# A change to a kernel

A Trainium2 kernel in Tile. Each change is traced through the code before it is run; then its result is given, and at the end why.

## The inputs

From the reference program:

~~~python
D_MODEL = 1024
BATCH = 1
SEQ = 1024
DEPTH = 2
CHUNK = 64
Q_BLOCK = 128
A_HEADS = 8
A_HEAD_DIM = 64
A_WIDTH = A_HEADS * A_HEAD_DIM
IDX_HEADS = 8
IDX_DIM = 64
TOPK_MAX = 256
B_WIDTH = 512
B_GROUPS = 8
SHORT_CONV = 3
C_WIDTH = 512
POOL_WINDOWS = (2, 4, 8, 16)
C_GROUPS = len(POOL_WINDOWS)
C_GROUP_DIM = C_WIDTH // C_GROUPS
D_HEADS = 8
D_NOPE = 64
D_ROPE = 32
D_V = 64
Q_LORA = 384
KV_LORA = 256
ROPE_BASE = 10000.0
D_FF = 2816
FFN_CONV = 3
LN_EPS = 1e-5
RMS_EPS = 1e-6
DN_ALPHA = (2 * DEPTH) ** 0.25
DN_BETA = (8 * DEPTH) ** -0.25
NEG = -1e30
EVEN_SIZES = (A_WIDTH, A_WIDTH, A_WIDTH, IDX_HEADS * IDX_DIM, IDX_DIM, IDX_HEADS,
              B_WIDTH, B_WIDTH, B_WIDTH)
EVEN_IN = sum(EVEN_SIZES)
EVEN_OUT = A_WIDTH + B_WIDTH
ODD_SIZES = (C_WIDTH, Q_LORA, KV_LORA, D_ROPE)
ODD_IN = sum(ODD_SIZES)
ODD_OUT = C_WIDTH + D_HEADS * D_V
N_EVEN = (DEPTH + 1) // 2
N_ODD = DEPTH // 2
kernel_name = "hybrid_streaming_dsa_shortconv_pool_mla"
~~~

The reference program's inputs, by name, type and shape:

~~~text
x: float32 [1, 1024, 1024]
c: float32 [1, 1024]
ada_w: float32 [2, 1024, 6144]
ada_b: float32 [2, 6144]
ln_mix_g: float32 [2, 1024]
ln_mix_b: float32 [2, 1024]
ln_ffn_g: float32 [2, 1024]
ln_ffn_b: float32 [2, 1024]
ev_w_in: float32 [1, 1024, 3656]
ev_conv_w: float32 [1, 3, 512]
ev_w_out: float32 [1, 1024, 1024]
od_w_in: float32 [1, 1024, 1184]
pool_w: float32 [1, 4, 128, 128]
pool_scale: float32 [1, 512]
q_norm_g: float32 [1, 384]
w_uq: float32 [1, 384, 768]
kv_norm_g: float32 [1, 256]
w_ukv: float32 [1, 256, 1024]
od_w_out: float32 [1, 1024, 1024]
ffn_w_up: float32 [2, 1024, 5632]
ffn_conv_w: float32 [2, 3, 5632]
ffn_w_down: float32 [2, 2816, 1024]
~~~

## The kernel

This version passes the check below. Parts that the changes do not touch are left out, as marked.

~~~python
import numpy as np
from contextlib import ExitStack
from copy import copy
from itertools import chain
import concourse.bass as bass
import concourse.tile as tile
from concourse import mybir
from concourse._compat import with_exitstack
F32 = mybir.dt.float32
F32R = mybir.dt.float32r
I32 = mybir.dt.int32
BF16 = mybir.dt.bfloat16
# ... lines 13 to 15 left out
PSUM = bass.MemoryType.PSUM
P = 128
D = 1024
S = 1024
KD = D // P
# ... lines 21 to 26 left out
LN_EPS = 1e-5
# ... lines 28 to 30 left out
LOWEST = -3e38
# ... lines 32 to 58 left out
def _chan(v):
    v = np.asarray(v)
    return np.ascontiguousarray(v.reshape(-1, P).T)
def layout(inp):
    a = {}
    inp = {k: np.asarray(v) for k, v in inp.items()}
    a["xT"] = np.ascontiguousarray(inp["x"][0].T).reshape(KD, P, S)
    a["cT"] = _chan(inp["c"][0])
    a["ada_w"] = np.ascontiguousarray(
        inp["ada_w"].reshape(DEPTH, D, 6, KD, P).transpose(0, 2, 3, 4, 1)
    )
    a["c_row"] = np.ascontiguousarray(np.broadcast_to(inp["c"], (P, D)))
    a["ada_0"] = np.ascontiguousarray(
        inp["ada_w"][0, :, : 2 * D].reshape(KD, P, 2, KD, P).transpose(3, 1, 0, 2, 4)
# ... lines 73 to 171 left out
    a["c_qs"] = np.ascontiguousarray(
        np.repeat((64 ** -0.5 / slopes).reshape(4, 2), 64, axis=1).T.astype(f)
# ... lines 174 to 187 left out
    a["c_mask"] = mk.reshape(32, 2 * S)
    return a
@with_exitstack
def trunk(ctx, tc, t, out):
    nc = tc.nc
    V, A, G, T = nc.vector, nc.scalar, nc.gpsimd, nc.tensor
    def pool(name, bufs=1, side="left", space=None):
        if space is not None:
            return tc.tile_pool(name=name, bufs=bufs, space=space, reuse_waits="tile")
        return tc.tile_pool(name=name, bufs=bufs, side=side, reuse_waits="tile")
    cpool = ctx.enter_context(pool("const"))
    wpool = ctx.enter_context(pool("w", bufs=3))
    mm = ctx.enter_context(pool("mm", bufs=4, space=PSUM))
    dram = ctx.enter_context(tc.tile_pool(name="dram", bufs=1, space=bass.MemoryType.DRAM))
    ctx.enter_context(tc.manual_schedule(engines={mybir.EngineType.PE}))
    clock = [0.0]
    later = []
    def spend(us):
        clock[0] += us
    def defer(delay, fn):
        later.append((clock[0] + delay, len(later), fn))
        later.sort(key=lambda e: e[0])
    def tick():
        while later and later[0][0] <= clock[0]:
            later.pop(0)[2]()
    def drain():
        while later:
            later.pop(0)[2]()
    def load(dst, src, eng=None):
        (eng or nc.sync).dma_start(dst, src)
    def const(name, shape, dt=F32, src=None):
        c = cpool.tile(shape, dt, name=name)
        load(c, t[src or name])
        return c
    def bank(name):
        return mm.tile([P, HALF], F32, tag="mm", name=name)
    aux = [None]
    def bank2(name):
        return aux[0].tile([P, S], F32, tag="s", name=name)
    def bank_aux(name):
        return aux[0].tile([P, HALF], F32, tag="aux", name=name)
    def half(hf):
        return slice(hf * HALF, (hf + 1) * HALF)
    def split(hi, lo, src, lo_eng="dve"):
        A.copy(hi, src)
        (V if lo_eng == "dve" else G).tensor_tensor(lo, src, hi.bitcast(F32), ALU.subtract)
    def fetch(src, name):
        raw = wpool.tile([P, 1024], F32, tag="raw", name=f"raw_{name}", bufs=2)
        load(raw[:, : src.shape[-1]], src)
        return raw
    def divide(raw, n, name, lo_eng="dve"):
        hi = wpool.tile([P, 1024], F32R, tag="whi", name=f"whi_{name}")
        lo = wpool.tile([P, 1024], F32R, tag="wlo", name=f"wlo_{name}")
        split(hi[:, :n], lo[:, :n], raw[:, :n], lo_eng=lo_eng)
        return hi[:, :n], lo[:, :n]
    def weights(src, name, lo_eng="dve"):
        raw = fetch(src, name)
        with tc.high_priority(offset=AHEAD):
            return divide(raw, src.shape[-1], name, lo_eng)
    def mm3(ps, w, x, start, stop, more=False):
        (wh, wl), (xh, xl) = w, x
        T.matmul(ps, lhsT=wh, rhs=xh, start=start, stop=False, skip_group_check=more)
        T.matmul(ps, lhsT=wh, rhs=xl, start=False, stop=False, skip_group_check=more)
        T.matmul(ps, lhsT=wl, rhs=xh, start=False, stop=stop, skip_group_check=more)
        spend(3 * max(ps.shape[-1], 60) / 2400.0)
    def project(ps, w, m, xs, stop=True):
        n = len(xs)
        for k in range(n):
            o = slice(k * m, (k + 1) * m)
            mm3(ps, (w[0][:, o], w[1][:, o]), xs[k], k == 0, stop and k == n - 1)
        tick()
    ident = const("ident", [P, P], src="c_id")
    ones = wpool.tile([P, 1024], F32, tag="raw", name="ones", bufs=2)[:, :2]
    V.memset(ones, 1.0)
    ones_r = cpool.tile([P, 2], F32R, name="ones_r")
    V.tensor_copy(ones_r, ones)
    cT = wpool.tile([P, 1024], F32, tag="raw", name="cT", bufs=2)[:, :KD]
    load(cT, t["cT"])
    ln = const("ln", [P, 8 * DEPTH * 4])
    cond = cpool.tile([P, KD], F32, name="cond")
# ... lines 268 to 273 stand in the diff
    def columns(hi, lo, n):
        ps = bank("cs")
        for j in range(n):
            for x in (hi, lo):
                T.matmul(
                    ps[:, 2 * j : 2 * j + 2],
                    lhsT=x[:, j * P : (j + 1) * P],
                    rhs=ones_r,
                    start=x is hi,
                    stop=x is lo,
                )
        spend(0.06 * n)
        return ps[:, : 2 * n].rearrange("p (a b) -> p a b", b=2)[:, :, 0]
    def bias_of(l, p):
        b = p.tile([P, 6, KD], F32, name=f"ada_b{l}", bufs=1)
        load(b, t["ada_b"][:, l * 48 : l * 48 + 48].rearrange("p (a b) -> p a b", b=KD))
        return b
    def set_mod(l, part, c, ps, bias):
        m_ = mod[l][:, part, c]
        V.tensor_tensor(m_, ps, bias[:, part, c], ALU.add)
        if part % 3:
            V.tensor_scalar(m_, m_, 1.0, None, ALU.add)
    class Modulation:
        def __init__(self, tp, bp, l, parts, n, bufs, cond=None, raws=()):
            self.bp, self.bias = bp, bias_of(l, bp)
            self.tp, self.l, self.n, self.bufs, self.raws = tp, l, n, bufs, raws
            self.todo = [(part, j) for part in parts for j in range(KD)]
            if cond is None:
                self.cond = tp.tile([P, D], F32, tag="cond", name=f"cond_row{l}", bufs=1)
                load(self.cond, t["c_row"])
                A.activation(self.cond, self.cond, AF.Silu)
            else:
                self.cond = cond
                load(raws[0], t["c_row"])
                A.activation(self.cond, raws[0], AF.Silu)
            self.done = 0
        def step(self):
            if self.done == len(self.todo):
                return
            part, j = self.todo[self.done]
            l, n = self.l, self.n
            if j == 0:
                self.acc = self.bp.tile([P, KD, D // n], F32, tag="mod_acc", name="mod_acc", bufs=2)
            for e in range(D // n):
                o = slice(e * n, (e + 1) * n)
                if self.raws:
                    raw = self.raws[(self.done + 1) % len(self.raws)]
                else:
                    raw = self.tp.tile([P, n], F32, tag="mod_raw", name="mod_raw", bufs=self.bufs)
                load(raw, t["ada_w"][l, part, j][:, o])
                V.tensor_tensor_reduce(
                    out=raw, in0=raw, in1=self.cond[:, o], scale=1.0, scalar=0.0,
                    op0=ALU.mult, op1=ALU.add, accum_out=self.acc[:, j, e : e + 1],
                )
            self.done += 1
            if j == KD - 1:
                a = self.acc
                for e in range(1, D // n):
                    V.tensor_tensor(a[:, :, 0], a[:, :, 0], a[:, :, e], ALU.add)
                set_mod(l, part, slice(0, KD), a[:, :, 0], self.bias)
    def lnp(which, l):
        o = (which * DEPTH + l) * 8
        return ln[:, o : o + 8]
    def affine(name, l, mix, ml, mp):
        g, b = (lnp(0, l), lnp(1, l)) if mix else (lnp(2, l), lnp(3, l))
        f = cpool.tile([P, 4, KD], F32, tag="affine", name=name, bufs=2)
        V.tensor_scalar(f[:, 0], g, ALPHA, None, ALU.mult)
        V.tensor_scalar(f[:, 1], b, ALPHA, None, ALU.mult)
        V.tensor_tensor(f[:, 2], g, mod[ml][:, mp + 1], ALU.mult)
        V.tensor_tensor(f[:, 3], b, mod[ml][:, mp + 1], ALU.mult)
        V.tensor_tensor(f[:, 3], f[:, 3], mod[ml][:, mp], ALU.add)
        return f
    xa_dram = dram.tile([2, KD, P, HALF], F32, name="xa_dram")
    class Stream:
        def __init__(self, name, norm=True):
            self.s = ExitStack()
            hp = self.s.enter_context(pool(f"h_{name}", side="right"))
            self.t = [hp.tile([P, 2, KD, HALF], F32R, name=f"h_{name}_{i}") for i in range(2)]
            self.name, self.n = name, ExitStack()
            if norm:
                self.r = self.n.enter_context(pool(f"r_{name}", bufs=10, side="right"))
                self.open_norm("0")
        def open_norm(self, e):
            self.tmp = self.n.enter_context(pool(f"ln{e}_{self.name}", bufs=2, side="right"))
            self.ones = self.tmp.tile([P, P], F32, tag="ones", name="ones_d", bufs=1)
            V.memset(self.ones, 1.0 / D)
        def open_rows(self):
            self.rows = self.n.enter_context(pool(f"rows_{self.name}", side="right"))
            self.left = {F32: [], F32R: []}
            self.order = ["u0", "rawg", "cond", "u0", "mod_raw", "rawg", "u1", "u1"]
        def row(self, tag, name, dt=F32):
            if tag == "mod_raw":
                return [self.rows.tile([P, HALF], dt, tag=tag, name=name, bufs=2) for _ in "01"]
            w = S + 2 if tag[0] == "u" else S
            x = self.rows.tile([P, w], dt, tag=tag, name=name, bufs=1 if tag == "cond" else 2)
            return [x[:, half(e)] for e in range(2)]
        def spare(self, name, dt=F32):
            if not self.left[dt]:
                self.left[dt] = self.row(self.order[0], name, dt)
                self.order.append(self.order.pop(0))
            return self.left[dt].pop(0)
        def xs(self, hf):
            return [(self.t[hf][:, 0, k], self.t[hf][:, 1, k]) for k in range(KD)]
        def close_norm(self):
            self.n.close()
        def close(self):
            self.n.close()
            self.s.close()
    SQUARES = [(f"sq{e}", "ln_sq", 1) for e in range(2)] + [
        (tag, "ln_sq") for tag in ("sq", "sq", "xo", "xo", "h32", "h32")
    ]
    class Norm:
        def __init__(self, st, hf, gate, first=False, r=None, acc=None):
            self.st, self.hf, self.gate, self.first = st, hf, gate, first
            self.r = r or [None] * KD
            self.c, self.end = slice(0, HALF), False
            self.acc = self.tile("acc", "ln_acc") if acc is None else acc
        def part(self, c):
            nm = copy(self)
            nm.c = c
            nm.r = [x[:, c] for x in self.r]
            nm.acc = nm.tile("acc", "ln_acc")
            return nm
        def tile(self, tag, name, bufs=None):
            n = self.c.stop - self.c.start
            return self.st.tmp.tile([P, HALF], F32, tag=tag, name=name, bufs=bufs)[:, :n]
        def residual(self, dt, ps):
            xa = self.st.tmp.tile([P, HALF], F32, tag="xa", name="xa")
            if self.first:
                load(xa, t["xT"][dt, :, half(self.hf)])
                G.tensor_scalar(xa, xa, ALPHA, 0.0, ALU.mult, ALU.add)
            else:
                load(xa, xa_dram[self.hf, dt])
            self.r[dt] = self.st.r.tile([P, HALF], F32, tag="r", name="r")
            self.gated(dt, ps, xa)
        def more(self, dt, ps):
            self.gated(dt, ps, self.r[dt])
        def gated(self, dt, ps, x):
            with tc.high_priority(offset=AHEAD):
                V.scalar_tensor_tensor(
                    self.r[dt], ps, self.gate[:, dt : dt + 1], x, ALU.mult, ALU.add
                )
        def add(self, n, order=range(KD)):
            r = self.r[order[n]]
            if n:
                eng = V if self.end and n >= KD - 1 else G
                with tc.high_priority(offset=AHEAD):
                    eng.tensor_tensor(self.acc, self.r[order[0]] if n == 1 else self.acc, r, ALU.add)
        def finish(self, f, h, dst=None, keep=False, delays=(3.0, 9.0)):
            self.f, self.h, self.dst, self.keep, self.delays = f, h, dst, keep, delays
            defer(delays[0], self.mean)
        def mean(self):
            r = self.r
            mean = bank_aux("ln_mean")[:, : self.c.stop - self.c.start]
            T.matmul(mean, lhsT=self.st.ones, rhs=self.acc, start=True, stop=True)
            spend(0.85)
            if self.end:
                self.sq = []
                with tc.high_priority(offset=AHEAD):
                    for dt in range(KD):
                        V.tensor_tensor(r[dt], r[dt], mean, ALU.subtract)
                        self.sq.append(self.tile(*SQUARES[dt]))
                        A.activation(self.sq[dt], r[dt], AF.Square)
                self.var()
                return
            acc = [self.tile(f"sq{e}", "ln_sq", 1) for e in range(2)]
            with tc.high_priority(offset=2 * AHEAD):
                for dt in range(KD):
                    V.tensor_tensor(r[dt], r[dt], mean, ALU.subtract)
                    e = dt % 2
                    if dt < 2:
                        A.activation(acc[e], r[dt], AF.Square)
                    else:
                        sq = self.tile("sq", "sq")
                        A.activation(sq, r[dt], AF.Square)
                        (G if e else V).tensor_tensor(acc[e], acc[e], sq, ALU.add)
            self.sq = acc
# ... lines 451 to 470 stand in the diff
                        xo, r[dt], f[:, 0, dt : dt + 1], f[:, 1, dt : dt + 1], ALU.mult, ALU.add
                    )
                else:
                    A.activation(
                        xo, r[dt], AF.Identity, bias=f[:, 1, dt : dt + 1],
                        scale=f[:, 0, dt : dt + 1],
                    )
                if self.h is None:
                    load(self.dst[dt, :, half(hf)][:, self.c], xo)
                    continue
                load(xa_dram[hf, dt], xo)
                h32 = r[dt] if self.keep else self.tile("h32", "h32")
                G.tensor_scalar(
                    h32, r[dt], f[:, 2, dt : dt + 1], f[:, 3, dt : dt + 1], ALU.mult, ALU.add
                )
                split(self.h.t[hf][:, 0, dt], self.h.t[hf][:, 1, dt], h32)
    class Early:
        def __init__(self, wsrc, k0, gate, first, ysplit, pool):
            self.pool = pool
            self.wsrc, self.k0, self.gate, self.first, self.ysplit = wsrc, k0, gate, first, ysplit
            self.steps = [(0, dt) for dt in range(KD)]
            self.loaded, self.ready = [], []
        def fetch(self):
            if not self.steps:
                return
            hf, dt = self.steps.pop(0)
            raw = self.pool.tile([P, 1024], F32, tag="raw", name=f"raw_{self.wsrc}_e", bufs=2)
            load(raw[:, :HALF], t[self.wsrc][dt][:, self.k0 * P : (self.k0 + 4) * P])
            load(raw[:, HALF:], t["xT"][dt, :, half(hf)] if self.first else xa_dram[hf, dt])
            self.loaded.append((hf, dt, raw))
        def prepare(self):
            if not self.loaded:
                return
            hf, dt, raw = self.loaded.pop(0)
            hi = wpool.tile([P, 1024], F32R, tag="whi", name=f"whi_{self.wsrc}_e")
            lo = wpool.tile([P, 1024], F32R, tag="wlo", name=f"wlo_{self.wsrc}_e")
            split(hi[:, :HALF], lo[:, :HALF], raw[:, :HALF])
            if self.first:
                G.tensor_scalar(raw[:, HALF:], raw[:, HALF:], ALPHA, 0.0, ALU.mult, ALU.add)
            self.ready.append((hf, dt, raw, hi, lo))
        def product(self):
            if self.ready:
                hf, dt, raw, hi, lo = self.ready[0]
                self.ps = bank("early")
                project(self.ps, (hi, lo), P, self.xs)
        def store(self):
            if self.ready:
                hf, dt, raw, hi, lo = self.ready.pop(0)
                xa, ps = raw[:, HALF:], self.ps
                V.scalar_tensor_tensor(xa, ps, self.gate[:, dt : dt + 1], xa, ALU.mult, ALU.add)
                load(xa_dram[hf, dt], xa)
        def stages(self):
            self.fetch()
            yield
            yield
            while self.loaded or self.ready:
                if self.loaded[0][1] == 0:
                    self.xs = []
                    yield from self.ysplit(self.loaded[0][0], self.xs)
                self.prepare()
                self.fetch()
                yield
                yield
                self.product()
                yield
                self.store()
                yield
    def out_proj(st, wsrc, k0, ysplit, gate, f, first):
        for hf in range(2):
            ks = range(8) if hf else range(k0, k0 + 4)
            xs = ysplit(hf, ks)
            nm = Norm(st, hf, gate, first and hf)
            held = []
            for dt in range(KD):
                src = t[wsrc][dt][:, ks[0] * P : (ks[-1] + 1) * P]
                w = weights(src, f"{wsrc}_{hf}_{dt}", lo_eng="pool" if hf else "dve")
                ps = bank("oproj")
                if hf == 0 and dt < 2:
                    project(ps, w, P, xs[:-1], stop=False)
                    held.append((dt, ps, w))
# ... lines 551 to 555 left out
                for e, ps, w in held:
                    if w is not None:
                        o = slice((len(xs) - 1) * P, len(xs) * P)
# ... lines 559 to 563 left out
    class Ffn:
# ... lines 565 to 586 left out
        def activate(self, pr, hf, us):
            y = []
            for n, (c, u) in enumerate(zip((pr, NPAIR + pr), us)):
                y.append(self.cv.tile([P, HALF], F32, tag=f"cv{n}", name="cv"))
                A.activation(y[n], u[:, 0:HALF], AF.Copy, scale=self.taps[:, c, 0:1])
                for k in (1, 2):
                    V.scalar_tensor_tensor(
                        y[n], u[:, k : k + HALF], self.taps[:, c, k : k + 1], y[n],
                        ALU.mult, ALU.add,
                    )
            A.activation(y[1], y[1], AF.Silu)
            V.tensor_tensor(y[0], y[0], y[1], ALU.mult)
# ... lines 599 to 638 left out
        def part(self, ps, w, xs, ks):
            for n, k in enumerate(ks):
                o = slice(k * P, (k + 1) * P)
# ... lines 642 to 646 left out
        def sums(self):
            st = self.st
            self.t1 = []
            for k in range(4):
# ... lines 651 to 653 left out
                G.tensor_tensor(b11, b[:, 0, k], b[:, 1, k], ALU.add)
                G.tensor_tensor(b21, b[:, 0, k + 4], b[:, 1, k + 4], ALU.add)
                t1 = st.tmp.tile([P, HALF], F32, tag=("xa", "acc")[k // 2], name="t1")
# ... lines 657 to 659 left out
                G.tensor_tensor(b21, b21, b22, ALU.subtract)
# ... lines 661 to 694 left out
        def prepare(self, n, name):
# ... lines 696 to 703 left out
            c0, c1 = slice(0, m), slice(m, 2 * m)
            with tc.high_priority(offset=AHEAD):
                s1, s2 = (tmp.tile([P, HALF], F32, tag="s", name="s", bufs=2)[:, :m] for _ in "12")
                G.tensor_tensor(s1, g[:, c0], g[:, c1], ALU.add)
                G.tensor_tensor(s2, s1, v[:, c0], ALU.subtract)
# ... lines 709 to 713 left out
                G.tensor_tensor(g[:, c0], v[:, c0], g[:, c0], ALU.subtract)
                G.tensor_tensor(v[:, c1], v[:, c1], s2, ALU.subtract)
# ... lines 716 to 720 left out
        def product(self, ps, w, b, start):
            n = len(b)
            for k in range(n):
                o = slice(k * P, (k + 1) * P)
# ... lines 725 to 729 left out
        def strassen(self):
# ... lines 731 to 734 left out
            first, second = slice(2, HALF + 2), slice(HALF + 2, S + 2)
# ... lines 736 to 820 left out
        def inputs(self, k, raw):
# ... lines 822 to 824 left out
            with tc.high_priority(offset=AHEAD):
                for n in range(4):
                    load(raw[n], self.z[len(REST) + k + n // 2 * 8, :, half(n % 2)])
                G.tensor_tensor(raw[1], raw[3], raw[1], ALU.subtract)
        def operands(self, k, which=slice(0, 7)):
            b11, t3, b21, b22 = self.raws[k]
            src = {"b11": b11, "b21": b21, "b22": b22, "t2": b11, "t1": b22, "t3": t3, "t4": b21}
            with tc.high_priority(offset=AHEAD):
                for e in SETS[which]:
                    x = self.at[k][e]
                    split(x[:, 0], x[:, 1], src[e], "pool" if e in POOLED[k] else "dve")
                    if e == "b11":
                        G.tensor_tensor(b11, t3, b11, ALU.add)
                    elif e == "b22":
                        G.tensor_tensor(b22, b22, b11, ALU.subtract)
                        G.tensor_tensor(b21, b21, b11, ALU.subtract)
# ... lines 841 to 844 left out
        def add(self, hf, dt, ps):
            r = self.res[hf][dt]
            with tc.high_priority(offset=2 * AHEAD):
                V.scalar_tensor_tensor(r, ps, self.gate[:, dt : dt + 1], r, ALU.mult, ALU.add)
        def down(self):
# ... lines 850 to 879 left out
            for n, (d, ks) in enumerate(UNITS):
# ... lines 881 to 884 left out
                if new:
                    self.operands(new, slice(0, 5))
# ... lines 887 to 902 left out
                if new:
                    self.operands(new, slice(5, 7))
# ... lines 905 to 923 left out
        def sum(self, n):
            if n == 0:
                acc = self.cv.tile([P, HALF], F32, tag="cv0", name="ln_acc")
                self.nm = Norm(self.st, 0, self.gate, r=self.res[0], acc=acc)
# ... lines 928 to 943 left out
        def left_weights(self, n, room):
            for i in range(4):
                with tc.high_priority(offset=AHEAD):
# ... lines 947 to 950 left out
                    c = slice(i % 2 * 2 * P, i % 2 * 2 * P + 2 * P)
# ... lines 952 to 956 left out
        def plain_product(self, ps, w, hf, dt, c=slice(0, HALF)):
# ... lines 958 to 963 left out
        def rest(self):
# ... lines 965 to 972 left out
            if last:
                parts = [nm.part(slice(o, o + 256)) for o in (0, 256)]
# ... lines 975 to 982 left out
    def ffn(l, st, gate, f, dst, between=None):
        Ffn(l, st, gate, f, dst, between)
    class Unit:
# ... lines 986 to 1005 left out
        def invert(self):
            self.rs = self.tmp.tile([P, 1], F32, tag="rs", name="rs", bufs=8)
            V.reciprocal(self.rs, self.ss)
        def normalise(self):
            pr = self.pr[:, : self.w]
            G.tensor_scalar(pr, pr, self.rs, 0.0, ALU.mult, ALU.add)
        def transpose(self):
            self.pt = []
            for c in range(0, self.i + 1, 4):
                m = min(4, self.i + 1 - c)
                pt = bank("pt")
                for j in range(m):
                    T.transpose(
                        pt[:, j * P : (j + 1) * P], self.pr[:, (c + j) * P : (c + j + 1) * P], ident
                    )
                spend(0.11 * m)
# ... lines 1022 to 1034 left out
        def values(self):
# ... lines 1036 to 1042 left out
            for j in range(self.i + 1):
                e = slice(1 if j == self.i else 0, 2)
# ... lines 1045 to 1047 left out
                T.matmul(
# ... lines 1049 to 1051 left out
                T.matmul(
# ... lines 1053 to 1055 left out
                spend(2 * ps.shape[-1] / 2400.0)
# ... lines 1057 to 1088 left out
    def scores(ps, i, qhl, khl, rows):
        qc = slice(i * P, (i + 1) * P)
# ... lines 1091 to 1100 left out
    def stack(dst, src, c, scale=None):
        for n in range(2):
            own, rest = slice(64 * n, 64 * n + 64), slice(64 - 64 * n, 128 - 64 * n)
            A.copy(dst[n][own, c], src[own])
            V.tensor_tensor(dst[n][rest, c], src[own], dst[n][own, c].bitcast(F32), ALU.subtract)
    def rows_of(n):
        n = n % 2
        return slice(64 * n, 64 * n + 64), slice(64 - 64 * n, 128 - 64 * n)
    def scores2(ps, i, q, kh, kl):
        qc = slice(i * P, (i + 1) * P)
        w = (i + 1) * P
        for c in range(0, w, HALF):
            e = min(c + HALF, w)
            T.matmul(ps[:, c:e], lhsT=q[:, qc], rhs=kh[:, c:e], start=True, stop=False)
            T.matmul(ps[:, c:e], lhsT=q[:, qc], rhs=kl[:, c:e], start=False, stop=True)
            spend(2 * max(e - c, 256) / 2400.0)
# ... lines 1117 to 1131 left out
    tmp = ipx.enter_context(pool("idxtmp", bufs=2, side="right"))
# ... lines 1133 to 1140 left out
    def start_load(k):
# ... lines 1142 to 1146 left out
        acc = tmp0.tile([P, 2 * P], F32, tag="acc0", name="acc0", bufs=2)
        V.tensor_scalar(acc, raw[:, 0], cond[:, 0:1], None, ALU.mult)
        for j in range(1, KD):
            V.scalar_tensor_tensor(acc, raw[:, j], cond[:, j : j + 1], acc, ALU.mult, ALU.add)
        hi = tmp0.tile([P, 2 * P], F32R, tag="hi0", name="hi0", bufs=2)
        lo = tmp0.tile([P, 2 * P], F32R, tag="lo0", name="lo0", bufs=2)
        split(hi, lo, acc)
        return x, hi, lo
    def start_mod(k, x, hi, lo):
        ps = columns(hi, lo, 2)
        for part in range(2):
            set_mod(0, part, slice(k, k + 1), ps[:, part : part + 1], bias0)
        A.activation(x, x, AF.Identity, bias=mod[0][:, 0, k : k + 1], scale=mod[0][:, 1, k : k + 1])
# ... lines 1160 to 1168 left out
    def start_products(k):
        for n, m, ps in first:
            for hf in range(len(ps) if isinstance(ps, list) else 2):
                d = ps[hf] if isinstance(ps, list) else ps[:m, half(hf)]
                o = slice(k * m, (k + 1) * m)
# ... lines 1174 to 1213 left out
    def more_queries(m, w=None):
        halves = range(2) if w is None else range(1, 2)
        w = w or weights(t["w_ev"][m], f"qi{m}")
        for hf in halves:
            ps = bank("qi")
            for k, x in enumerate(h.xs(hf)):
                o = slice(k * P, (k + 1) * P)
# ... lines 1221 to 1228 left out
    for i in range(8):
        T.transpose(ps[:, 8 * i : 8 * i + 8], wiT[64:72, i * P : (i + 1) * P], ident[64:72, 64:72])
# ... lines 1231 to 1234 left out
        return tmp.tile([P, S], F32, tag=tag, name=tag)
    class Projections:
# ... lines 1237 to 1244 left out
        def steps(self):
# ... lines 1246 to 1253 left out
            for n, (nm, m) in enumerate(kinds):
                for hf in range(2):
                    ps = bank(nm)
                    for k, x in enumerate(h.xs(hf)):
                        o = slice(k * P, (k + 1) * P)
# ... lines 1259 to 1272 left out
        def leave(self, nm, m, hf, ps):
            c = half(hf)
            if nm == "q":
                A.activation(q32[:, m, c], ps, AF.Copy, scale=qs[:, m : m + 1])
# ... lines 1277 to 1286 left out
            elif nm == "xb":
# ... lines 1288 to 1291 left out
                V.tensor_tensor(u[:, 2 + hf * HALF : 2 + (hf + 1) * HALF], ps, self.conv["cg"][:, c], ALU.mult)
                if hf:
                    self.taps(m)
            else:
                V.tensor_tensor(yb[:, m, c], ps, yb[:, m, c], ALU.mult)
        def rows(self, m, hf, vt):
            ps = bank("vT")
            for j in range(4):
                T.transpose(ps[:, j * P : (j + 1) * P], vt[:, j * P : (j + 1) * P], ident)
            spend(0.45)
            dst = v32[:, hf * 4 : hf * 4 + 4, m * P : (m + 1) * P]
            self.after(0, lambda: A.copy(dst, ps.rearrange("p (a b) -> p a b", b=P)))
        def taps(self, m):
            u, y = self.conv["u"], yb[:, m]
            A.mul(y, u[:, 0:S], ctap[:, m, 0:1])
            for k in (1, 2):
                V.scalar_tensor_tensor(
                    y, u[:, k : k + S], ctap[:, m, k : k + 1], y, ALU.mult, ALU.add
# ... lines 1310 to 1312 left out
    mods = Modulation(modp, modp, 0, range(2, 4), D, 3)
    def index(heads, others, rate):
        n = 0.0
        for i in range(7, 1, -1):
            w_ = (i + 1) * P
            for hd in heads:
# ... lines 1319 to 1325 left out
                if hd == 0:
                    V.tensor_scalar(dd[i], rl[:, :w_], wc, None, ALU.mult)
                else:
                    V.scalar_tensor_tensor(dd[i], rl[:, :w_], wc, dd[i], ALU.mult, ALU.add)
# ... lines 1330 to 1361 left out
    tmp = prj.enter_context(pool("prj", bufs=1, side="right"))
# ... lines 1363 to 1368 left out
    mods = Modulation(None, tk, 0, range(4, 6), D, 0, cond_row, (eq, pre))
    def count(cnt, d, w, thr, op):
        V.tensor_scalar(junk[0][:, :w], d, thr, 0.0, op, ALU.add, accum_out=cnt)
    class Rows:
# ... lines 1373 to 1387 left out
        def setup(self):
# ... lines 1389 to 1392 left out
            V.tensor_scalar(self.sig, self.pos, 2.0, -1.0, ALU.mult, ALU.add)
            V.tensor_tensor(self.kk, self.pos, lim[:, 6:12], ALU.mult)
            V.tensor_tensor(self.kk, self.kk, lim[:, 0:6], ALU.add)
            for j, d, w in self.blk:
                V.tensor_scalar(d, d, self.col(self.sig, j), None, ALU.mult)
                self.exclude(j)
                a, b = (-2.0, float(w + 1)) if j in ON_ACT else (-1.0, float(w))
                V.tensor_scalar(self.col(self.limit, j), self.col(self.kk, j), a, b, ALU.mult, ALU.add)
# ... lines 1401 to 1403 left out
        def signs(self):
            for j in ON_ACT:
                _, d, w = self.blk[j]
                A.activation(
                    junk[1][:, :w], d, AF.Sign, bias=self.col(self.cand.bitcast(F32), j),
                    scale=-1.0, accum_out=self.col(self.cnt, j),
# ... lines 1410 to 1418 left out
        def step_up(self):
            V.tensor_copy(self.cand.bitcast(F32), self.tau.bitcast(F32))
            for j in ON_ACT:
# ... lines 1422 to 1427 left out
                V.tensor_scalar(eq[:, :w], d, c, 2 * BIG, ALU.is_le, ALU.mult)
# ... lines 1429 to 1431 left out
        def result(self):
            V.tensor_tensor(self.xt, self.cand.bitcast(F32), self.sig, ALU.mult)
            for j, d, w in self.blk:
                V.tensor_scalar(d, d, self.col(self.sig, j), None, ALU.mult)
                self.exclude(j)
                count(self.col(self.cnt, j), d, w, self.col(self.xt, j), ALU.is_gt)
            V.tensor_scalar(self.need, self.cnt, -1.0, float(TOPK), ALU.mult, ALU.add)
        def mask(self):
            for j, d, w in self.blk:
# ... lines 1441 to 1443 left out
                V.scalar_tensor_tensor(
                    eq[:, :w], pre[:, :w], self.col(self.need, j), eq[:, :w], ALU.is_le, ALU.mult
                )
                V.scalar_tensor_tensor(d, d, x1, eq[:, :w], ALU.is_le, ALU.subtract)
                V.scalar_tensor_tensor(d, d, -BIG, dtab[:, S - w :], ALU.mult, ALU.add)
# ... lines 1449 to 1454 left out
    with tc.manual_schedule(engines={E.DVE}):
# ... lines 1456 to 1472 left out
        doubled(0, slice(0, S), V)
        stacked(0, slice(0, S), V)
# ... lines 1475 to 1486 left out
    with ExitStack() as s:
        pp = s.enter_context(pool("pair", bufs=2, side="right"))
        tmp = s.enter_context(pool("att", bufs=3, side="right"))
# ... lines 1490 to 1494 left out
        def prepare(hd):
            heads_[hd] = [pp.tile([P, S], F32R, tag=tag, name=tag) for tag in ("q", "kh", "kl")]
            for fn in (doubled, stacked):
                for hf in range(2):
                    fn(hd, half(hf), G)
                    yield
        def prepare_v(m):
            v = vs[m] = pp.tile([P, 8, 2, P], F32R, tag="v", name="v")
            for hf in range(2):
                r = slice(4 * hf, 4 * hf + 4)
# ... lines 1505 to 1507 left out
        def unit(m, i, n, first):
            w = (i + 1) * P
            slope = 2.0 ** -(2 * m + n + 1)
            rows = slice(64 * n, 64 * n + 64)
            def peak(ps, pr, mx):
                V.tensor_tensor_reduce(
                    out=pr, in0=ps, in1=dd[i] if i >= 2 else dtab[:, S - w :],
                    scale=-slope, scalar=-LOWEST, op0=ALU.add, op1=ALU.min, accum_out=mx,
                )
            def weigh(ps, pr, mx, ss):
                A.activation(pr, pr, AF.Exp, bias=mx, scale=-1.0, accum_out=ss)
# ... lines 1519 to 1592 left out
    def rotate(dst, ps, a0, rtab0, c, tmp, tag1, tag2):
        t1 = tmp.tile([P, HALF], F32, tag=tag1, name="rot1", bufs=2)
        t2 = tmp.tile([P, HALF], F32, tag=tag2, name="rot2", bufs=1) if tag2 else h.spare("rot2")
        V.tensor_tensor(t1[64:96], ps[a0 : a0 + 32], rope[rtab0 : rtab0 + 32, c], ALU.mult)
        V.tensor_tensor(
            t2[64:96], ps[a0 + 32 : a0 + 64], rope[rtab0 + 32 : rtab0 + 64, c], ALU.mult
        )
        V.tensor_tensor(dst, t1[64:96], t2[64:96], ALU.add)
    with ExitStack() as s:
        tmp = s.enter_context(pool("odprj", bufs=1))
        edge = tmp.tile([P, 4, 16], F32, name="edge")
        V.memset(edge, 0.0)
        def latents(hf, z, acc, n, mi, lo):
            ps = bank("ms")
            T.matmul(ps, lhsT=ones_lat[:, mi], rhs=acc, start=True, stop=True)
            spend(0.85)
            rstd = h.spare("zrstd")
            A.activation(rstd, ps, AF.Sqrt, bias=eps_rms)
            V.reciprocal(rstd, rstd)
            for m in range(n):
                V.scalar_tensor_tensor(
                    z[m], z[m], latg[:, lo + m : lo + m + 1], rstd, ALU.mult, ALU.mult
# ... lines 1615 to 1629 left out
        for hf in range(2):
            c = half(hf)
            xs = h.xs(hf)
            for base, n, mi, lo in ((4, 3, 0, 0), (7, 2, 1, 3)):
                z = []
                acc = tmp.tile([P, HALF], F32, tag="zacc", name="zacc", bufs=2)
# ... lines 1636 to 1641 left out
                if not (hf or mi):
                    for k in PAIRED:
                        o = slice(k * P, (k + 1) * P)
# ... lines 1645 to 1650 left out
                for m in range(n):
                    ps = blocks[m][0]
                    z.append(h.spare("z"))
                    with tc.high_priority(offset=AHEAD):
                        A.copy(z[m], ps)
                        if m == 0:
                            A.activation(acc, ps, AF.Square)
                        else:
                            sq = h.spare("zsq")
                            A.activation(sq, ps, AF.Square)
                            V.tensor_tensor(acc, acc, sq, ALU.add)
                defer(
                    9.0 if mi == 0 else 6.0, lambda hf=hf, z=z, acc=acc, n=n, mi=mi, lo=lo: latents(hf, z, acc, n, mi, lo)
# ... lines 1664 to 1666 left out
            for m in (3, 0, 1, 2) if hf else range(4):
# ... lines 1668 to 1684 left out
                if hf == 0:
                    V.tensor_tensor(s_[:, 16:32], s_[:, 16:32], icnt[:, m], ALU.mult)
# ... lines 1687 to 1690 left out
                V.scalar_tensor_tensor(
                    pd[:, o:], s_[:, 16 + o :], 1.0 / win, u[:, 16 + o :], ALU.mult, ALU.subtract
# ... lines 1693 to 1701 left out
    with ExitStack() as s:
        vp = s.enter_context(pool("mlav", side="right"))
        pp = s.enter_context(pool("mlap", bufs=2, side="right"))
        tmp = s.enter_context(pool("mlat", bufs=2, side="right"))
# ... lines 1706 to 1713 left out
        for n, tiles in enumerate((qtile, ktile)):
# ... lines 1715 to 1761 left out
        def prepare_v(hd):
            v = vv_[hd] = pp.tile([P, 8, P], F32R, tag="v", name="v")
            for o in (0, 4):
                r = slice(o, o + 4)
# ... lines 1766 to 1770 left out
        def unit(hd, i, first):
            m, n = hd // 2, hd % 2
            def sc(ps):
                scores(ps, i, qq_[hd], kk_[hd], slice(0, P))
            def peak(ps, pr, mx):
                V.tensor_reduce(mx, ps, AX.X, ALU.max, negate=True)
            def weigh(ps, pr, mx, ss):
                A.activation(pr, ps, AF.Exp, bias=mx, accum_out=ss)
# ... lines 1779 to 1789 left out
        for j in range(8):
            ps = bank("uv")
            o = slice(j * P, (j + 1) * P)
# ... lines 1793 to 1839 left out
    last = cpool.tile([P, 4, KD], F32, tag="affine", name="last", bufs=2)
# ... lines 1841 to 1854 left out
def kernel(**inputs):
# ... lines 1856 to 1863 left out
    y = r.results[0]["out_xT"].reshape(D, S)
    return np.ascontiguousarray(y.T)[None]
~~~

## The check

Each version is built for the chip and then run in the instruction-level simulator with its race detector on. The run must end, and the outputs must be finite and agree with the reference within bounds. A version can fail by a data race, a semaphore race, a deadlock, NaN or inf, wrong values, a read of memory that it has not written, or a refusal by the build. The simulator fills memory that was never written with NaN and refuses most reads of bytes that still belong to an earlier tile. Tile gives a tile its slot at its first write; tiles of one tag take their slots in the order in which the code first writes them, while other ready work may be reordered; a deadlock over slots is found when the kernel is built.

## Change 1, to the kernel above

~~~diff
--- before.py
+++ after.py
@@ -268,6 +268,8 @@
     A.activation(cond, cT, AF.Silu)
     eps_ln = cpool.tile([P, 1], F32, name="eps_ln")
     V.memset(eps_ln, LN_EPS)
+    eps_row = cpool.tile([P, 1], F32, name="eps_row")
+    V.memset(eps_row, LN_EPS * 4 / D)
     eps_rms = cpool.tile([P, 1], F32, name="eps_rms")
     V.memset(eps_rms, RMS_EPS)
     mod = [cpool.tile([P, 6, KD], F32, name=f"mod{l}") for l in range(DEPTH)]
@@ -451,20 +453,33 @@
             defer(self.delays[1], self.var)
         def var(self):
             r, f, hf = self.r, self.f, self.hf
-            var = bank_aux("ln_var")[:, : self.c.stop - self.c.start]
+            q = (self.c.stop - self.c.start) // 2
+            var = bank_aux("ln_var")[:, :q]
             n = len(self.sq)
-            for e in range(n):
-                T.matmul(var, lhsT=self.st.ones, rhs=self.sq[e], start=e == 0, stop=e == n - 1)
+            for g in range(2):
+                for e in range(n):
+                    T.matmul(
+                        var[64 * g : 64 * g + 64], lhsT=self.st.ones[:, :64],
+                        rhs=self.sq[e][:, g * q : g * q + q], start=e == 0, stop=e == n - 1,
+                    )
             spend(1.7)
-            rstd = self.tile("acc", "rstd")
+            rs = self.tile("acc", "rstd")[:, :q]
             with tc.high_priority(offset=2 * AHEAD):
-                A.activation(rstd, var, AF.Sqrt, bias=eps_ln)
-                V.reciprocal(rstd, rstd)
+                A.activation(rs, var, AF.Sqrt, bias=eps_row, scale=4.0 / D)
+                V.reciprocal(rs, rs)
+            rstd = bank_aux("rstd")[:, : 2 * q]
+            for g in range(2):
+                r_ = slice(64 * g, 64 * g + 64)
+                T.matmul(
+                    rstd[:, g * q : g * q + q], lhsT=self.st.ones[r_], rhs=rs[r_], start=True,
+                    stop=True,
+                )
+            spend(1.2)
             pooled = ()
             if rstd.shape[-1] < HALF:
                 pooled = (3, 5) if self.end else PAIRED
             for dt in PAIRED:
-                (G if dt in pooled else V).tensor_tensor(r[dt], r[dt], rstd, ALU.mult)
+                V.tensor_tensor(r[dt], r[dt], rstd, ALU.mult)
                 xo = r[dt] if self.h is None else self.tile("xo", "xo")
                 if self.end and dt in (3, 5, 6, 7):
                     (G if dt in pooled else V).tensor_scalar(
~~~

### Trace

1. The diff, hunk by hunk.
- Hunk 1: adds `eps_row`, a [128, 1] F32 tile in `cpool`, set by `V.memset` to `LN_EPS * 4 / D`.
- Hunk 2a: `var` becomes [128, q] of an "aux" PSUM tile, q = half the column count; the matmuls write `var[0:64]` and `var[64:128]` with `ones[:, :64]` and halves of `self.sq[e]`.
- Hunk 2b: Sqrt and reciprocal act on `rs`, a [128, q] slice of an "acc" tile, with `bias=eps_row, scale=4.0 / D`.
- Hunk 2c: `rstd` is now a second "aux" PSUM tile, [128, 2q], written by two matmuls with operands on partitions 0-63 and 64-127.
- Hunk 2d: the multiply `r[dt] * rstd` always runs on V.

2. `eps_row`. It is written once by the memset at the top, before any `var()` call reads it as a bias. Its value is 1e-5 × 4 / 1024 = 3.906e-8. The growth in `cpool` is one padded column, too small to sum.

3. Shapes. S = 1024 and `range(2)` halves give HALF = 512, so a `bank_aux` tile is 512 × 4 B = 2 KiB, one bank. A full Norm has `c = slice(0, HALF)`: q = 256, 2q = 512. A `part(slice(o, o + 256))` has q = 128, 2q = 256. `self.tile` returns [128, n] with n = 2q, so `self.sq[e][:, g*q : g*q+q]` covers 0:256 and 256:512 (or 0:128 and 128:256), inside the tile. `mean()` writes all n columns of each `sq` through `A.activation(..., AF.Square)`, so nothing unwritten is read.

4. The variance matmuls, full Norm, n = 2.
- g=0, e=0: out `var[0:64, 0:256]`, start. g=0, e=1: accumulates, stop.
- g=1, e=0: out `var[64:128, 0:256]`, start. g=1, e=1: accumulates, stop.
With `self.end`, n = 8 and each group has eight matmuls. Does the second start clear the bits of the first group? The Trainium skill, page "PSUM — Partial Sum Buffer", states that a first matmul clears written-bits for the bank only on the quadrants it writes. Group 0 holds quadrants 0-1, group 1 quadrants 2-3, and group 0 has issued all its matmuls first in any case. Both groups contract over K = 128 from partition 0, so they are column tiles (0 and 64) of the same row position, on disjoint partitions. lhsT is [128, 64], giving M = 64, equal to the output's partition count. All 128 partitions × q columns are written before the Sqrt reads them.

5. The arithmetic. `ones` holds 1/D, so `var[p, j]` = v, the variance of token g·q + j, on each of the 64 partitions of group g. `rs` = 1 / sqrt(4/D · v + 4·eps/D) = sqrt(D/4) / sqrt(v + eps) = 16 / sqrt(v + eps). The broadcast matmul sums 64 partitions with weight 1/1024: 64/1024 × 16 = 1. So `rstd[:, g*q + j]` = 1 / sqrt(v + eps) for token g·q + j, which lines up with column g·q + j of `r[dt]`. The scale factors are powers of two and the values match the old formula.

6. Operand legality. ScalarE reads `var` from PSUM and writes SBUF, as before. `V.tensor_tensor(r[dt], r[dt], rstd, ALU.mult)` has one PSUM input, which is allowed, and hunk 2d takes GpSimd off it. The remaining `G if dt in pooled` line reads `r[dt]` and `f`, both SBUF. `rstd.shape[-1]` is 2q, equal to the old width, so `pooled` is unchanged. In the broadcast matmuls `ones[r_]` is [64, 128] and `rs[r_]` is [64, q]; both start at partition 0 for g=0 and at 64 for g=1, a legal row position.

7. Slots. "acc": `rs` takes the place of the old `rstd` tile one for one, and is released earlier, after two matmuls. "aux": each Norm now takes three tiles (mean, var, rstd) in place of two. Can the third wait in a cycle? `rstd` is first written after `reciprocal(rs)`, which follows the Sqrt, the last reader of `var`; so even one slot is free by then. The `rstd` tile is released after eight V multiplies, each in place on `r[dt]`, needing no new slot. Any earlier holder of an "aux" slot has its readers written earlier in the code, and they depend only on earlier PE work. The lines creating `aux[0]` and its `bufs` are left out; the printed lines show no cycle.

8. The two broadcast matmuls side by side on PE.
- g=0: rows 0-63 of the array, out `rstd[0:128, 0:256]`, bytes 0-1023 of the bank.
- g=1: rows 64-127, out `rstd[0:128, 256:512]`, bytes 1024-2047 of the same bank.
For a part, the ranges are bytes 0-511 and 512-1023, again one bank. Written-bits first: g=1's start clears bits over the whole bank but not data, and nothing accumulates afterwards, so columns 0:256 survive. 

9. Are the two writes kept apart in time? They are consecutive in the loop, with `spend(1.2)` only after both; `spend` merely advances the Python `clock`. Both depend on the same `reciprocal(rs, rs)` and the same slot, so once g=0 may start, g=1 has no further wait. There is no data dependency between them: the column ranges are disjoint. They have different row positions (0 and 64, K = 64 each) and both write all four quadrants of one bank. The Trainium skill, page "TensorE: Matmul & The Clock Gate", states that matmuls start and end in program order but that matmuls in distinct row groups run concurrently, starting a few nanoseconds apart; program order therefore does not separate them. The PSUM page cited in step 4 adds that different row tiles may not access one bank at once, that software has to synchronise them, and that such a pair was measured to raise the collision error. Two TensorE instructions in Tile get queue order only, and two row tiles can be separated by having a PSUM tile each. Here `rstd = bank_aux("rstd")[:, : 2 * q]` is a single tile for both. This is a PSUM bank conflict, present in every call of `var()`, first in layer 0's `out_proj`.

10. Remaining places. V reads `rstd` after both matmuls, ordered by Tile's cross-engine bank tracking. The PE order is fixed by `manual_schedule`, so PE stalls behind Sqrt and reciprocal, which costs time only. No wait is lost with the removed lines, since Tile generates the semaphores from the accesses.

11. Weighing. Shapes, written-bits, values, engine legality and slots close in steps 2-7 and 10. The open fault is step 9: two row tiles write one bank back to back with nothing between them, on every schedule. The build meets the kernel first and could in principle refuse the pair, but no printed line points to that, nor to a slot deadlock. The forecast is a failure by PSUM bank conflict at the `rstd[:, g * q : g * q + q]` matmuls.

Verdict before the run: it fails with a data race (chance of passing: 24 in 100).

### Result

The version failed with a data race.

~~~text
PsumBankConflict: PSUM bank conflict (core 0): PE WRITE(rstd_5677) and the earlier PE WRITE(rstd_5677) both use PSUM bank 4, partitions 0-31, and nothing orders them: the earlier instruction is PE instruction #2694 and engine PE is only synchronized with PE instructions through #2693. PSUM collision: two Tensor Engine matmuls from different row tiles (stationary operands at SBUF partitions 0 and 64, tiling mode 64x128) write the same PSUM bank quadrant (partitions 0-127 and 0-127) without ordering. The PE array runs different row tiles of one tiling mode concurrently; on trn2 this is NRT error 1004 (PSUM_COLLISION) at 4 or more fp32 columns per matmul and silently wrong sums at 1-2 columns.
Prior Instruction I-5678 :  PE Matmult wait:S[DVE_49]>=896 out=[dt.float32@rstd_5677_set:[[512, 128], [1, 256]]] in=[dt.float32@rstd_5674_set:[[512, 64], [1, 256]], dt.float32@ones_d_5299_set:[[128, 64], [1, 128]]] start_tensor_calc=True stop_tensor_calc=True tile_size=(64, 128) tile_position=(0, 0) 
Current Instruction I-5679 :  PE Matmult out=[dt.float32@rstd_5677_set+256:[[512, 128], [1, 256]]] in=[dt.float32@rstd_5674_set+32768:[[512, 64], [1, 256]], dt.float32@ones_d_5299_set+8192:[[128, 64], [1, 128]]] start_tensor_calc=True stop_tensor_calc=True tile_size=(64, 128) tile_position=(64, 0)  update:S[PE_49]+=2
~~~

## Why change 1 failed

Another version passed the same check. Against the failing version:

~~~diff
--- before.py
+++ after.py
@@ -359,6 +359,10 @@
             self.tmp = self.n.enter_context(pool(f"ln{e}_{self.name}", bufs=2, side="right"))
             self.ones = self.tmp.tile([P, P], F32, tag="ones", name="ones_d", bufs=1)
             V.memset(self.ones, 1.0 / D)
+            self.spread = self.tmp.tile([P, 2, P], F32, tag="spread", name="spread", bufs=1)
+            for g in range(2):
+                for r_ in range(2):
+                    V.memset(self.spread[64 * r_ : 64 * r_ + 64, g], 1.0 / D if g == r_ else 0.0)
         def open_rows(self):
             self.rows = self.n.enter_context(pool(f"rows_{self.name}", side="right"))
             self.left = {F32: [], F32R: []}
@@ -469,9 +473,8 @@
                 V.reciprocal(rs, rs)
             rstd = bank_aux("rstd")[:, : 2 * q]
             for g in range(2):
-                r_ = slice(64 * g, 64 * g + 64)
                 T.matmul(
-                    rstd[:, g * q : g * q + q], lhsT=self.st.ones[r_], rhs=rs[r_], start=True,
+                    rstd[:, g * q : g * q + q], lhsT=self.st.spread[:, g], rhs=rs, start=True,
                     stop=True,
                 )
             spend(1.2)
~~~

The fault is the loop `for g in range(2)` that fills `rstd = bank_aux("rstd")[:, : 2 * q]` with `lhsT=self.st.ones[r_], rhs=rs[r_]`. With `r_ = slice(64 * g, 64 * g + 64)` the operands start at partitions 0 and 64, so I-5678 runs at `tile_position=(0, 0)` and I-5679 at `(64, 0)`: two row tiles of the 64x128 mode. Each writes 256 fp32 columns on partitions 0-127 of bank 4, at offsets 0 and 256. I-5678 waits on `S[DVE_49]>=896`; I-5679 carries no wait, and PE is synchronized only through #2693. The deciding rule is in the message and in the Trainium skill, page "PSUM — Partial Sum Buffer": different row tiles may not access one bank at once, and software has to keep them apart. The two agree.

The repair is a cure. It drops `r_` and uses `lhsT=self.st.spread[:, g], rhs=rs`, both on all 128 partitions from 0, so both matmuls share one row position. The memsets put `1.0 / D` on group g's 64 partitions and 0.0 on the other 64, so the sum stays 64/1024 × 16 = 1.

A chip would be harmed (not run): that page reports error 1004 from 4 fp32 columns per matmul upward, and these write 256.

The trace in hindsight. Step 9 decided it: row positions 0 and 64 writing one `rstd` tile with no wait between them, as I-5678 and I-5679 show; step 8's columns 0:256 and 256:512 match offsets 0 and 256. Step 7 named the left-out `aux[0]` pool lines, and step 9's placing of the first failure in layer 0's `out_proj` rested on left-out call sites that the message does not name. The result settles step 11's doubt: the build neither refused the pair nor found a slot deadlock. The passing version keeps the variance matmuls, `eps_row` and the third "aux" tile, which bears out steps 4, 5 and 7 in the simulator.

To carry over. When a change slices `lhsT` and `rhs` of consecutive matmuls to different start partitions, check whether their outputs share a PSUM bank and quadrant; disjoint columns of one tile and PE program order do not keep two row tiles apart.
